# A change to a kernel

A Trainium2 kernel in Tile. Each change is traced through the code before it is run; then its result is given, and at the end why.

## The inputs

From the reference program:

~~~python
D_MODEL = 1024
BATCH = 1
SEQ = 512
DEPTH = 1
PLE_DIM = 256
D_RG = D_MODEL // 2
RG_BLOCKS = 8
RG_BLOCK = D_RG // RG_BLOCKS
CONV_WIDTH = 4
RG_C = 8.0
D_HG = D_MODEL // 2
HG_HEAD_DIM = 128
HG_HEADS = D_HG // HG_HEAD_DIM
HG_CHUNK = 64
D_MIX = D_RG + D_HG
D_IN = 2 * D_RG + 4 * D_HG
EPS = 1e-6
DEPTH_2 = 4
CTX_LEN = 256
GRID_W = 64
N_MIXERS = 3
N_CONV_LAYERS = (DEPTH_2 + 2) // N_MIXERS
N_RWKV_LAYERS = (DEPTH_2 + 1) // N_MIXERS
N_ATTN_LAYERS = DEPTH_2 // N_MIXERS
CONV_WIDTH_2 = 31
RWKV_HEAD = 64
RWKV_HEADS = D_MODEL // RWKV_HEAD
DECAY_LORA = 64
ICLR_LORA = 64
ATTN_HEAD = 128
ATTN_Q_HEADS = D_MODEL // 64
ATTN_KV_HEADS = ATTN_Q_HEADS // 2
ATTN_GROUP = ATTN_Q_HEADS // ATTN_KV_HEADS
ATTN_QW = ATTN_Q_HEADS * ATTN_HEAD
ATTN_KVW = ATTN_KV_HEADS * ATTN_HEAD
Q_BLOCK = 128
ROPE_THETA = 10000.0
AXIS_DIM = ATTN_HEAD // 2
NORM_EPS = 1e-6
LN_EPS = 1e-5
GN_EPS = 64e-5
_drawn_inputs = setup_inputs
def setup_inputs(seed=0):
    out = dict(first_inputs(seed))
    for name, value in second_inputs(seed + 1).items():
        if name != "x":
            out[name + "_2"] = value
    return out
def setup_inputs(seed=0):
    import zlib
    import numpy as np
    out = dict(_drawn_inputs(seed))
    spreads = {}
    factors = {'conv_b': 2.735,
     'rg_ba': 8.0,
     'rg_bx': 6.442,
     'hg_lb': 8.0,
     'ple_norm_w': 2.824,
     'b_ple_gate': 2.79,
     'norm_g_2': 2.88,
     'conv_db_2': 4.808,
     'conv_ln_g_2': 5.447,
     'conv_ln_b_2': 6.332,
     'rwkv_w1_2': 8.0,
     'rwkv_w2_2': 8.0,
     'rwkv_a0_2': 3.354,
     'rwkv_a1_2': 2.955,
     'rwkv_a2_2': 2.873,
     'rwkv_ln_g_2': 8.0,
     'rwkv_ln_b_2': 8.0,
     'attn_q_g_2': 8.0,
     'attn_k_g_2': 8.0,
     'final_g_2': 2.864}
    for name, (base, spread) in spreads.items():
        noise = np.random.default_rng([zlib.crc32(name.encode()), seed]).standard_normal(out[name].shape)
        drawn = base * np.exp(spread * noise) if base else spread * noise
        out[name] = jnp.asarray(drawn.astype(out[name].dtype))
    for name, factor in factors.items():
        out[name] = (out[name] * factor).astype(out[name].dtype)
    return out
~~~

## The kernel

This version passes the check below. Parts that the changes do not touch are left out, as marked.

~~~python
import math
from contextlib import ExitStack
import numpy as np
import concourse.bass as bass
import concourse.tile as tile
from concourse import mybir
from concourse._compat import with_exitstack
F32 = mybir.dt.float32
F32R = mybir.dt.float32r
AF = mybir.ActivationFunctionType
ALU = mybir.AluOpType
AX = mybir.AxisListType
PSUM = bass.MemoryType.PSUM
DRAM = bass.MemoryType.DRAM
P = 128
D = 1024
T = 512
TC = 256
TA = T + TC
KT = D // P
TILES = [0, 128, 256, 384]
EPS = 1e-6
T3=0
WPRIO = 200
CPRIO = 800
FB=[int(c) for c in "2221122333"]
RB=2
LB=8
BA=[int(c) for c in "0100"]
NE=2
DQ=lambda nc,i: {"s":nc.sync,"a":nc.scalar,"p":nc.gpsimd}["ssss"[i]]
WB=3
AP=[int(c) for c in "11"]
LT=2
MS=9
CB=4
CK=256
HP1=60
# ... lines 39 to 45 stand in the diff
    ("hg_lb", 8), ("hg_norm_w", 1), ("ple_norm_w", 8), ("norm_g_2", 32), ("c_2", 8), ("c_ctx_2", 8),
    ("mod_b_2", 96), ("conv_db_2", 16), ("conv_ln_g_2", 16), ("conv_ln_b_2", 16), ("conv_dw_2", 496),
    ("rwkv_mu_2", 48), ("rwkv_w0_2", 16), ("rwkv_a0_2", 16), ("rwkv_k_k_2", 8), ("rwkv_k_a_2", 8),
    ("rwkv_r_k_2", 8), ("rwkv_ln_g_2", 8), ("rwkv_ln_b_2", 8),
]
COL = {}
_n = 0
for _name, _c in VECS:
    COL[_name] = _n
    _n += _c
NCOL = _n
NGRP = (NCOL + P - 1) // P
class Ctx:
    pass
class K:
    def __init__(self, tc, ins, taps=None):
        self.tc = tc
        self.nc = tc.nc
        self.ins = ins
        self.taps = taps or {}
        self.es = ExitStack()
        self.wprio = WPRIO
    def tap(self, name, ap):
        if name in self.taps:
            self.nc.sync.dma_start(self.taps[name], ap)
    def pool(self, es, name, bufs=1, **kw):
        return es.enter_context(self.tc.tile_pool(name=name, bufs=bufs, **kw))
    def setup(self):
        nc, es = self.nc, self.es
        self.const = self.pool(es, "const")
        self.small = self.pool(es, "small", bufs=3)
        self.open_w(side="right")
        self.ident = self.const.tile([P, P], F32, name="ident")
        self.cols = self.const.tile([P, NCOL], F32, name="cols")
        self.eps6 = self.const.tile([P, 1], F32, name="eps6")
        nc.vector.memset(self.eps6, EPS)
        self.eps5 = self.const.tile([P, 1], F32, name="eps5")
        nc.vector.memset(self.eps5, 1e-5)
        self.inv_d = self.const.tile([P, P], F32, name="inv_d")
        nc.vector.memset(self.inv_d, 1.0 / D)
        self.eps12 = self.const.tile([P, 1], F32, name="eps12")
        nc.vector.memset(self.eps12, 1e-12)
        self.epsg = self.const.tile([P, 1], F32, name="epsg")
        nc.vector.memset(self.epsg, 256e-5)
        self.KC, self.KA, self.NK = KC_OFF, KC_OFF["ka"], KC_OFF["nk"]
    def open_w(self, bufs=WB, **kw):
        self.wes = ExitStack()
        self.wpool = self.pool(self.wes, "wpool", bufs=bufs, **kw)
        self.open_psum()
    def close_w(self):
        self.pes.close()
        self.wes.close()
    def open_psum(self):
        self.pes = ExitStack()
        self.pmm = self.pool(self.pes, "pmm", bufs=6, space=PSUM)
        self.ptr = self.pool(self.pes, "ptr", bufs=2, space=PSUM)
    def open_stream(self, **kw):
        self.ses = ExitStack()
        return self.pool(self.ses, "stream", **kw).tile([P, 4, D], F32, name="X")
    def open_ctx(self, **kw):
        return self.pool(self.ses, "streamc", **kw).tile([P, 2, D], F32, name="XC")
    def mm(self):
        return self.pmm.tile([P, 512], F32, name="mm")
    def close_stream(self):
        self.ses.close()
    def load_cols(self, g0, g1):
        with self.tc.tile_pool(name="colp", bufs=2) as pool:
            self._load_cols(pool, g0, g1)
    def _load_cols(self, pool, g0, g1):
        nc = self.nc
        for g in range(g0, g1):
            r0, r1 = g * P, min(NCOL, (g + 1) * P)
            rows = pool.tile([P, P], F32, name="rows")
            for name, cnt in VECS:
                a, b = max(COL[name], r0), min(COL[name] + cnt, r1)
                if a >= b:
                    continue
                src = self.ins[name]
                nd = len(src.shape)
                if nd > 1:
# ... lines 126 to 134 left out
    def split_w(self, raw, n, eng="act"):
# ... lines 136 to 142 left out
        nc.vector.tensor_tensor(lo[:, :n], raw, hi[:, :n].bitcast(F32), ALU.subtract)
# ... lines 144 to 199 left out
    def normed_T(self, X, gain, pool):
# ... lines 201 to 203 left out
        with self.tc.tile_pool(name="ntw", bufs=1) as work:
# ... lines 205 to 210 left out
            for k in range(KT):
# ... lines 212 to 216 left out
                nc.vector.scalar_tensor_tensor(lo[:, k, :], ps, g, hi[:, k, :].bitcast(F32), ALU.mult, ALU.subtract)
        return hi, lo
    def split_x(self, hi, lo, x, act=False):
# ... lines 220 to 224 left out
        nc.vector.tensor_tensor(lo, x, hi.bitcast(F32), ALU.subtract)
    def first_block(self, X):
        nc, ins = self.nc, self.ins
        with ExitStack() as es:
            big = self.pool(es, "fb")
            mix = big.tile([P, KT, T], F32, name="mix")
            with ExitStack() as es2:
# ... lines 232 to 256 left out
                ab, e, z, z2, acc, c4, c4n = [up.tile([P, 4], F32, name=f"sp{i}") for i in range(7)]
# ... lines 258 to 264 left out
                nc.vector.tensor_scalar(acc, z2, 1.0 / 17.0, 1.0 / 15.0, ALU.mult, ALU.add)
                for q in (13, 11, 9, 7, 5, 3, 1):
                    nc.vector.tensor_tensor(acc, acc, z2, ALU.mult)
                    nc.vector.tensor_scalar(acc, acc, 1.0 / q, None, ALU.add)
                nc.vector.tensor_tensor(acc, acc, z, ALU.mult)
                nc.vector.tensor_scalar(ab, ab, 0.0, None, ALU.max)
                nc.vector.scalar_tensor_tensor(acc, acc, 2.0, ab, ALU.mult, ALU.add)
                nc.vector.tensor_scalar(c4, acc, -4.0, None, ALU.mult)
                nc.vector.tensor_scalar(c4n, acc, 4.0, None, ALU.mult)
# ... lines 274 to 314 left out
                nc.vector.tensor_tensor(e0, l0, m, ALU.subtract)
                nc.vector.tensor_tensor(e1, l1, m, ALU.subtract)
# ... lines 317 to 336 left out
                for hf in range(2):
# ... lines 338 to 375 left out
                    nc.vector.tensor_tensor(b3, blast.unsqueeze(2).to_broadcast([P, 16, 64]), b3, ALU.subtract)
# ... lines 377 to 442 left out
        with ExitStack() as es2:
# ... lines 444 to 449 left out
            for k in range(2):
# ... lines 451 to 454 left out
                nc.vector.tensor_tensor(pl[:, k, :], ps, ph[:, k, :].bitcast(F32), ALU.subtract)
# ... lines 456 to 586 left out
    def residual(self, work, gate, x, t, ns, ps):
        nc = self.nc
        tmp = work.tile([P, 512], F32, name="restmp", bufs=2)
        nc.vector.tensor_tensor(tmp, ps, gate[:, ns], ALU.mult)
        nc.vector.tensor_tensor(x[:, t, ns], x[:, t, ns], tmp, ALU.add)
    def conv_layer(self, i, X, XC):
# ... lines 593 to 606 left out
        with ExitStack() as es:
            es2 = es.enter_context(ExitStack())
            hp = self.pool(es2, "cvh", side="right")
            hh, hl = self.hT_split(segs, gs, sh, hp)
            yp = self.pool(es, "cv")
            sg = yp.tile([P, KT, W], F32, name="sg")
            cv = yp.tile([P, KT, W], F32, name="cvo")
            warm = yp.tile([P, 1], F32, name="warm")
            dwh = yp.tile([P, 32, KT], F32, name="dwh")
            nc.vector.memset(dwh[:, 31, :], 0.0)
            nc.vector.tensor_scalar(dwh.rearrange("p a b -> p (a b)")[:, 0:31 * KT], self.col("conv_dw_2", 248 * j, 248), 0.5, None, ALU.mult)
            dwq = yp.tile([P, 4, 8, KT], F32, name="dwq")
            ps = self.ptr.tile([P, 512], F32, name="tr")
            for g in range(4):
                for q in range(4):
                    nc.tensor.matmul(ps[32 * q:32 * q + 32, 64 * g:64 * g + 64], self.ident[:, 32 * g:32 * g + 32],
                                     dwh[:, q::4, :], start=True, stop=True)
            nc.scalar.activation(dwq.rearrange("p g m k -> p (g m k)"), ps[:, 0:256], AF.Copy)
            id32 = yp.tile([P, 32], F32, name="id32")
            nc.vector.tensor_reduce(id32, self.ident.rearrange("p (g c) -> p c g", g=4), axis=AX.X, op=ALU.add)
            shift = yp.tile([P, W], F32, name="shift")
            sel = yp.tile([P, 2, P], F32, name="lnsel")
            for i in range(2):
                nc.vector.tensor_tensor(sel[:, i, :], self.ident[:, 32 * i:32 * i + 1].to_broadcast([P, P]),
                                        self.ident[:, 64 + 32 * i:65 + 32 * i].to_broadcast([P, P]), ALU.add)
            if ns == 2:
                nc.gpsimd.memset(sg[:, :, 256:272], 0.0)
                nc.gpsimd.memset(shift[:, 256:272], 0.0)
                nc.gpsimd.memset(cv[:, :, 256:272], 0.0)
            sums = [self.mm()]
            if ns == 2:
                sums.insert(0, self.ptr.tile([P, 512], F32, name="tr"))
            for ps in sums:
                nc.tensor.matmul(ps[:, 0:1], self.inv_d, self.inv_d[:, 0:1], start=True, stop=True)
            with es2:
                xh, xl = (lambda k: hh[:, k, :]), (lambda k: hl[:, k, :])
                work = self.pool(es2, "cvw", bufs=2)
                def proj(sec, kt):
                    ps = [self.mm() for _ in range(ns)]
                    self.linear_fm([ps[q][:, :lens[q]] for q in range(ns)], w_in, sec * D + kt * P, xh, xl, spans)
                    return ps
                def gate(kt):
                    ps = proj(2, kt)
                    for q in range(ns):
                        nc.scalar.activation(sg[:, kt, offs[q]:offs[q] + lens[q]], ps[q][:, :lens[q]], AF.Silu)
                def gated(kt):
                    pb, pa = proj(1, kt), proj(0, kt)
                    yp_ = work.tile([P, W + 32], F32, name="ypad", bufs=3)
                    nc.gpsimd.memset(yp_[:, 0:15], 0.0)
                    if ns == 2:
                        nc.gpsimd.memset(yp_[:, 271:287], 0.0)
                    nc.gpsimd.memset(yp_[:, W + 15:W + 32], 0.0)
                    with self.tc.high_priority(offset=CPRIO):
                        for q in range(ns):
                            y = yp_[:, 15 + offs[q]:15 + offs[q] + lens[q]]
                            nc.scalar.activation(y, pb[q][:, :lens[q]], AF.Tanh, scale=0.5)
                            nc.vector.scalar_tensor_tensor(y, y, 1.0, pa[q][:, :lens[q]], ALU.add, ALU.mult)
                    return yp_
                def spread(kt, yp_):
                    w = work.tile([P, 8, 4, 32], F32, name="wst", bufs=1)
                    nc.vector.tensor_tensor(w, dwq[:, :, :, kt].rearrange("p g m -> p m g").unsqueeze(3).to_broadcast([P, 8, 4, 32]),
                                            id32.unsqueeze(1).unsqueeze(1).to_broadcast([P, 8, 4, 32]), ALU.mult)
                    y4 = work.tile([P, 4, W + 28], F32, name="y4", bufs=1)
                    for g in range(4):
                        for q in range(4):
                            nc.sync.dma_start(y4[32 * q:32 * q + 32, g, :], yp_[32 * g:32 * g + 32, q:q + W + 28])
                    return y4, w
                def conv_pe(kt, y4, w):
                    ps = [self.mm() for _ in range(ns)]
                    for q in range(ns):
                        for m in range(8):
                            for g in range(4):
                                nc.tensor.matmul(ps[q][32 * g:32 * g + 32, :lens[q]], w[:, m, g, :],
                                                 y4[:, g, offs[q] + 4 * m:offs[q] + 4 * m + lens[q]], start=m == 0, stop=m == 7)
                    for q in range(ns):
                        sl = slice(offs[q], offs[q] + lens[q])
                        nc.vector.scalar_tensor_tensor(cv[:, kt, sl], ps[q][:, :lens[q]], self.col("conv_db_2", 8 * j + kt),
                                                       shift[:, sl], ALU.add, ALU.subtract)
                def conv_dve(kt, yp_):
                    acc = cv[:, kt, :]
                    nc.vector.tensor_scalar(acc, yp_[:, 0:W], dwh[:, 0, kt:kt + 1], self.col("conv_db_2", 8 * j + kt),
# ... lines 688 to 702 stand in the diff
                        for k in (kt, kt + 1):
                            sq = work.tile([P, 512], F32, name="sq")
                            nc.scalar.activation(sq[:, :lens[q]], cv[:, k, sl], AF.Square)
                            rhs += [cv[:, k, sl], sq[:, :lens[q]]]
                        if kt == KT - 2 and ns == 1:
                            nc.scalar.activation(warm, sq[:, 0:1], AF.Sqrt)
                        for i, x in enumerate(rhs):
                            nc.tensor.matmul(sums[q][32 * i:32 * i + 32, :lens[q]], self.inv_d[:, 0:32], x,
                                             start=kt == 0, stop=kt == KT - 2)
# ... lines 712 to 725 stand in the diff
                        sums_of(kt - 3)
                gate(KT - 2)
                conv_pe(KT - 1, *ops[KT - 1])
                sums_of(KT - 2)
                gate(KT - 1)
            self.wprio = WPRIO
            with ExitStack() as es2:
                op = self.pool(es2, "cvo", side="right")
                hi = op.tile([P, KT, W], F32R, name="cy_hi")
                lo = op.tile([P, KT, W], F32R, name="cy_lo")
                es3 = es2.enter_context(ExitStack())
                work = self.pool(es3, "cvlw", bufs=2)
                mean = work.tile([P, W], F32, name="mean", bufs=1)
                rstd = work.tile([P, W], F32, name="rstd", bufs=1)
                if ns == 2:
                    nc.gpsimd.memset(mean[:, 256:272], 0.0)
                    nc.gpsimd.memset(rstd[:, 256:272], 1.0)
                ssb = work.tile([P, W], F32, name="ssb", bufs=1)
                stat = [[self.mm(), self.mm()] for _ in range(ns)]
                for q in range(ns):
                    sv = ssb[:, offs[q]:offs[q] + lens[q]]
                    nc.scalar.activation(sv, sums[q][:, :lens[q]], AF.Copy)
                    for i in range(2):
                        nc.tensor.matmul(stat[q][i][:, :lens[q]], sel[:, i, :], sv, start=True, stop=True)
                chunks = [(0, 0, CK), (0, CK, 512)] if ns == 1 else [(0, 0, 256), (1, 0, 512)]
                chunks = [(a + offs[q], b + offs[q], stat[q][0][:, a:b], stat[q][1][:, a:b]) for q, a, b in chunks]
                def norm(k, a, b, eng):
                    y = cv[:, k, a:b]
                    eng.tensor_tensor(y, y, mean[:, a:b], ALU.subtract)
                    nc.vector.tensor_tensor(y, y, rstd[:, a:b], ALU.mult)
                    nc.scalar.activation(y, y, AF.Silu, scale=self.col("conv_ln_g_2", 8 * j + k),
                                         bias=self.col("conv_ln_b_2", 8 * j + k))
                    nc.vector.tensor_tensor(y, y, sg[:, k, a:b], ALU.mult)
                    nc.scalar.activation(hi[:, k, a:b], y, AF.Copy)
                    nc.vector.tensor_tensor(lo[:, k, a:b], y, hi[:, k, a:b].bitcast(F32), ALU.subtract)
                for a, b, s1, s2 in chunks:
                    nc.scalar.activation(rstd[:, a:b], s1, AF.Square)
                for a, b, s1, s2 in chunks:
                    nc.vector.tensor_tensor(rstd[:, a:b], s2, rstd[:, a:b], ALU.subtract)
                    nc.scalar.activation(rstd[:, a:b], rstd[:, a:b], AF.Sqrt, bias=self.eps5)
                for a, b, s1, s2 in chunks:
                    nc.scalar.activation(mean[:, a:b], s1, AF.Copy)
                for c, (a, b, s1, s2) in enumerate(chunks):
                    with self.tc.high_priority(offset=HP1 if c == 0 else 0):
                        nc.vector.reciprocal(rstd[:, a:b], rstd[:, a:b])
                        norm(0, a, b, nc.gpsimd)
                for k in range(1, KT):
                    norm(k, 0, W, nc.gpsimd)
                es3.close()
                work = self.pool(es2, "cvrw", bufs=2)
                gates = [self.bcast_cols(op, f"gate{q}", lambda k, s=s: ga[:, k, s:s + 1]) for q, (x, nt, s) in enumerate(segs)]
                tiles = [(q, t) for q, (x, nt, s) in enumerate(segs) for t in range(nt)]
                for nh in range(2):
                    nsl = slice(nh * 512, (nh + 1) * 512)
                    def done(jj, t, ps, nsl=nsl):
                        q, tt = tiles[jj]
                        self.residual(work, gates[q], segs[q][0], tt, nsl, ps)
                    self.linear_tm(w_out, nh * 512, lambda k: hi[:, k, :], lambda k: lo[:, k, :],
                                   [offs[q] + t * P for q, t in tiles], done, last=1 + nh * (LG - 1))
    def final(self, X, out):
        nc = self.nc
        with ExitStack() as es:
            st = self.pool(es, "fin", bufs=2)
            fw = self.bcast_row("fg", self.ins["final_g_2"], st)
            rstd = self.rms_rstd(X, 4, st)
            ov = out.rearrange("o (t p) n -> p (o t) n", p=P)
            for i in range(4):
                nc.vector.scalar_tensor_tensor(X[:, i, :], X[:, i, :], rstd[:, i:i + 1], fw, ALU.mult, ALU.mult)
                nc.sync.dma_start(ov[:, i, :], X[:, i, :])
    def rwkv_layer(self, X, XC):
        nc, ins, tc = self.nc, self.ins, self.tc
        NP, H = 8, 16
        dh = 0.5 * math.exp(-0.5)
        gs, sh, ga = self.modulation(1)
        dram = lambda name, shape: tc.dram_tile(list(shape), F32, name=name)
        xd, xcd = dram("x_spill", (P, 4, D)), dram("xc_spill", (P, 2, D))
        k_d, rn_d = dram("k_d", (NP, P, TA)), dram("rn_d", (H, TA))
        r_d = dram("r_d", (NP, P, TA))
        f_d, ar_d = [[dram(f"{n}{d}_d", (12, P, NP, 2, 64)) for d in range(2)] for n in ("f", "ar")]
        pc_d = dram("pc_d", (2, P, NP, 12))
# ... lines 806 to 865 left out
        def lerped(n, first=False):
            his, los = [], []
            for k in range(KT):
                if first:
                    nc.gpsimd.tensor_tensor(xx[:, k, :], h[:, k, 0:WH], h[:, k, 2:WH + 2], ALU.add)
                    nc.vector.scalar_tensor_tensor(xx[:, k, :], xx[:, k, :], 0.5, h[:, k, 1:WH + 1], ALU.mult, ALU.subtract)
# ... lines 872 to 875 left out
        def low_rank():
            for nm, n, outs in (("rwkv_w1_2", 1, t1), ("rwkv_a1_2", 4, a1)):
# ... lines 878 to 899 left out
                for d in range(2):
                    nc.scalar.activation(outs[d][hs[0]], hi[hs[d]].bitcast(F32), AF.Copy)
                    nc.vector.tensor_tensor(outs[d][hs[1]], t[hs[d]], hi[hs[d]].bitcast(F32), ALU.subtract)
# ... lines 903 to 993 left out
        def features(p):
            lw = []
            for src in (w2, a2):
# ... lines 997 to 1002 left out
                nc.vector.tensor_tensor(wl, w32[hs[0]], wh[hs[0]].bitcast(F32), ALU.subtract)
# ... lines 1004 to 1331 left out
        for nh in range(2):
# ... lines 1333 to 1335 left out
            def done_v(j, t, ps, nh=nh, lnb=lnb):
# ... lines 1337 to 1345 left out
                nc.vector.tensor_tensor(vc, p3, bc(m), ALU.subtract)
# ... lines 1347 to 1380 left out
        with ExitStack() as es:
# ... lines 1382 to 1387 left out
            for t in early + late:
# ... lines 1389 to 1395 left out
                for q in range(2):
# ... lines 1397 to 1402 left out
                    nc.vector.tensor_tensor(lo[:, 4 * q:4 * q + 4, rows], p3, hv.bitcast(F32), ALU.subtract)
# ... lines 1404 to 1418 left out
    def attn_layer(self, X, XC):
# ... lines 1420 to 1426 left out
        with ExitStack() as esl:
# ... lines 1428 to 1439 left out
            def split(hi, lo, x):
                nc.gpsimd.tensor_scalar(hi, x, 1.0, 1.0, ALU.mult, ALU.mult)
                (nc.gpsimd if AP[0] else nc.vector).tensor_tensor(lo, x, hi.bitcast(F32), ALU.subtract)
# ... lines 1443 to 1554 left out
            with ExitStack() as es:
# ... lines 1556 to 1592 left out
                def probs(hd, kt):
# ... lines 1594 to 1599 left out
                    nc.vector.tensor_tensor(u.tl, pt, u.th.bitcast(F32), ALU.subtract)
                def values(hd, kt, th, tl):
# ... lines 1602 to 1607 left out
                    if kt == 5:
# ... lines 1609 to 1614 left out
                        for a, n, hi, lo in parts(hd):
                            nc.scalar.activation(hi, g4[:, a:a + n], AF.Copy)
                            (nc.gpsimd if AP[1] else nc.vector).tensor_tensor(lo, g4[:, a:a + n], hi.bitcast(F32), ALU.subtract)
# ... lines 1618 to 1638 left out
            with ExitStack() as es:
                op = self.pool(es, "ato", side="right")
                work = self.pool(es, "atow", bufs=2, side="right")
                gate = self.bcast_cols(op, "agate", lambda k: ga[:, k, 0:1])
                for nh in range(2):
                    nsl = slice(nh * 512, (nh + 1) * 512)
                    self.linear_tm(w_out, nh * 512, lambda k: Gated(k, 0), lambda k: Gated(k, 1), TILES,
                                   lambda j, t, ps, nsl=nsl: self.residual(work, gate, X, j, nsl, ps), kts=16,
# ... lines 1647 to 1763 left out
~~~

## The check

Each version is built for the chip and then run in the instruction-level simulator with its race detector on. The run must end, and the outputs must be finite and agree with the reference within bounds. A version can fail by a data race, a semaphore race, a deadlock, NaN or inf, wrong values, a read of memory that it has not written, or a refusal by the build. The simulator fills memory that was never written with NaN and refuses most reads of bytes that still belong to an earlier tile. Tile gives a tile its slot at its first write; tiles of one tag take their slots in the order in which the code first writes them, while other ready work may be reordered; a deadlock over slots is found when the kernel is built.

## Change 1, to the kernel above

~~~diff
--- before.py
+++ after.py
@@ -39,7 +39,6 @@
 LG=2
 EXP=[int(c) for c in "0001"]
 NAS=[[int(c) for c in x] for x in "00001121200000 00000101000000 00000010100000".split()]
-GL=2
 PEK=((2,4,6,7),(3,6,7))
 VECS = [
     ("norm_mix_w", 8), ("conv_w", 16), ("conv_b", 4), ("rg_ba", 4), ("rg_bx", 4), ("rg_lambda", 4),
@@ -688,15 +687,16 @@
                                             ALU.mult, ALU.add)
                     for tap in range(1, 31):
                         nc.vector.scalar_tensor_tensor(acc, yp_[:, tap:tap + W], dwh[:, tap, kt:kt + 1], acc, ALU.mult, ALU.add)
-                    if kt:
+                    if kt > 1:
                         nc.vector.tensor_tensor(acc, acc, shift, ALU.subtract)
-                def shift_of(kt):
-                    acc = cv[:, kt, :]
+                def first_shift():
+                    acc = cv[:, 0, :]
                     for q in range(ns):
                         ps, sl = self.mm(), slice(offs[q], offs[q] + lens[q])
                         nc.tensor.matmul(ps[:, :lens[q]], self.inv_d, acc[:, sl], start=True, stop=True)
                         nc.scalar.activation(shift[:, sl], ps[:, :lens[q]], AF.Copy, scale=float(KT))
-                    nc.vector.tensor_tensor(acc, acc, shift, ALU.subtract)
+                    for kt in range(2):
+                        nc.vector.tensor_tensor(cv[:, kt, :], cv[:, kt, :], shift, ALU.subtract)
                 def sums_of(kt):
                     for q in range(ns):
                         rhs, sl = [], slice(offs[q], offs[q] + lens[q])
@@ -712,14 +712,14 @@
                 on_pe, ops, self.wprio = PEK[ns - 1], {}, CPRIO
                 for kt in range(KT):
                     yp_ = gated(kt)
-                    if kt == 1:
-                        shift_of(0)
+                    if kt == 2:
+                        first_shift()
                     if kt in on_pe:
                         ops[kt] = spread(kt, yp_)
                     else:
                         conv_dve(kt, yp_)
-                    if kt >= GL:
-                        gate(kt - GL)
+                    if kt == 1 or kt > 2:
+                        gate(max(0, kt - 2))
                     if kt - 1 in on_pe:
                         conv_pe(kt - 1, *ops[kt - 1])
                     if kt % 2 and kt > 2:
~~~

### Trace

1. The diff, in order.
   - Hunk 1 removes the module constant `GL=2`.
   - Hunk 2a changes `if kt:` to `if kt > 1:` before the in-place subtraction of `shift` in `conv_dve`. It touches `cv[:, kt, :]` and `shift`.
   - Hunk 2b replaces `shift_of(kt)` with `first_shift()`. It touches `cv[:, 0:2, :]`, `shift`, one `mm` PSUM tile per segment, and `inv_d`.
   - Hunk 3a moves the call from `kt == 1` to `kt == 2`, after `gated(2)`.
   - Hunk 3b changes the gate schedule from `kt >= GL` with `gate(kt - GL)` to `kt == 1 or kt > 2` with `gate(max(0, kt - 2))`. It touches `sg[:, kt, :]`, `mm` tiles and the weight stream.

2. Does anything still name `GL`? The printed uses were `if kt >= GL:` and `gate(kt - GL)`, and both go. `last=1 + nh * (LG - 1)` names `LG`, which stays as `LG=2`. Lines left out cannot be checked, and no printed line needs `GL`.

3. Gate coverage, by hand:
   - kt=0: neither condition holds, so no gate.
   - kt=1: `max(0, -1)` = 0, so gate(0).
   - kt=2: no gate.
   - kt=3: gate(1). kt=4: gate(2). kt=5: gate(3). kt=6: gate(4). kt=7: gate(5).
   - After the loop, the unchanged lines run `gate(KT - 2)` = gate(6) and `gate(KT - 1)` = gate(7).

   Each of 0 to 7 runs exactly once, so all eight rows of `sg` are written before `norm` reads `sg[:, k, a:b]`. With ns=2 the gap columns 256:272 are still zeroed by the gpsimd memset.

4. Which path do tiles 0 and 1 take? `PEK=((2,4,6,7),(3,6,7))`, so for ns=1 and ns=2 alike kt=0 and kt=1 go through `conv_dve`. Each writes all W columns of `cv[:, kt, :]`, first by `tensor_scalar` and then by 30 taps. Neither now subtracts `shift`, since 0 and 1 fail `kt > 1`. The loop `for kt in range(2)` in `first_shift` then subtracts it once from each. No tile is skipped or shifted twice.

5. Is `shift` written before every reader? `first_shift()` is called at kt=2 before `spread` or `conv_dve`.
   - ns=1: tile 2 is on PE. Its `conv_pe(2)`, which reads `shift[:, sl]`, is issued at kt=3. Tiles 3 and 5 use `conv_dve` and read it at kt=3 and kt=5. Tiles 4, 6 and 7 are evacuated in later trips.
   - ns=2: `conv_dve(2)` runs in trip 2 itself, right after the `first_shift()` call, and subtracts the finished values. Tile 3 is evacuated at kt=4.

   With ns=2, `shift[:, 256:272]` is memset to 0 and the ACT copies fill the two segments, so the full-width subtraction reads written bytes. With ns=1 the single segment fills it. The dependency of these reads on the ACT writes is traced by Tile because they follow in code order.

6. Could the mean be taken from a changed tile? The matmul reads `acc[:, sl]` with `acc = cv[:, 0, :]`. All segments' matmuls come before the subtraction loop, and tile 0 is still unshifted at that point because `conv_dve(0)` does not subtract. The result is 8 * (1/1024) * the sum over 128 partitions, which is the old value. The subtraction of tile 0 writes what the matmul read; that write-after-read is between DVE and PE on a traced tile, and gets a semaphore.

7. Is the inner name `kt` harmful? It is local to `first_shift`, so the caller's loop variable stays 2, and the following `if kt in on_pe` tests 2. The closure reads `cv`, `shift`, `offs`, `lens` and `ns`, all defined before the call.

8. Does `sums_of` see shifted data? The first call is at kt=3 (`kt % 2 and kt > 2`), as `sums_of(0)`. It reads `cv[:, 0]` and `cv[:, 1]`. Both subtractions were issued in trip 2. The later calls are `sums_of(2)` at kt=5, `sums_of(4)` at kt=7 and `sums_of(6)` after the loop. Tiles 2 and 3 are ready at kt=5: for ns=2, `conv_pe(3)` came at kt=4. Tiles 4 and 5 are done by kt=7.

9. Slots of tag `mm`: 6 buffers, one kept by `sums` for the whole phase, 5 left. Worst case is ns=2.
   - Trip 1: gated(1) takes 4 and is released by tanh and `scalar_tensor_tensor`. gate(0) takes 2, released by Silu.
   - Trip 2: gated(2) takes 4, then first_shift takes 2, each released by its ACT copy.

   The first_shift matmul waits on conv_dve(0), issued two trips earlier, and conv_dve(0) waits on nothing held by a later `mm` tile. Every release depends only on instructions earlier in code order, so no cycle appears.

10. Slots of `ypad`: 3 buffers. yp_(0), yp_(1) and yp_(2) fill them in trips 0 to 2. yp_(3) needs one of these slots to be released, for example yp_(0)'s when conv_dve(0) is finished, and that reads yp_(0), `dwh` and the `conv_db_2` column. Moving the shift later does not lengthen a `ypad` lifetime, since the subtraction does not read it. `y4` and `wst` have one buffer: spread(7) waits for conv_pe(6), issued later in the same trip. Between the two stands only gate(5), in the old and new schedule alike. It uses `mm`, weights and `sg`, none of which needs spread(7).

11. Weight stream: `linear_fm` is left out. The visible calls request section 2, tile 0 earlier, then gated(2) and gated(3), then gate(1). Each call names its own column offset `sec * D + kt * P`, and no printed line depends on the previous pattern of calls.

12. Operand legality: the new subtraction has SBUF fp32 inputs and output over all 128 partitions, all starting at partition 0. It therefore meets none of the different-quadrant trouble that the Trainium skill's VectorE page describes. The PSUM tile stays within a bank: at most 512 fp32 columns, a closed single-matmul group read by ScalarE after it. By the skill's PSUM page, two engines accessing one bank at the same time is the danger; here the tile has a bank of its own, and ScalarE reads it after the matmul.

13. Weighing: the riskiest new access is the read of unshifted-then-shifted `cv[:, 1, :]` by `sums_of(0)`. It is closed by `for kt in range(2)` in `first_shift`, issued in trip 2 before trip 3. The residue of doubt is the unseen weight code and its order of requests. The forecast is that this reordering gives the same values and ends normally.

Verdict before the run: it passes the check (chance of passing: 94 in 100).

### Result

The version passed the check. It also gave the right result on a Trainium2 chip.

## Why change 1 passed

A near version read memory that it had not written, or went out of bounds:

~~~text
RuntimeError: Attempt to read data for sbuf tensor shift_3111 (id: 357) accessed memory that's potentially conflicting with
  - hT_lo_2407 (line 202, 
~~~

From that version to this one:

~~~diff
--- before.py
+++ after.py
@@ -688,13 +688,14 @@
                     for tap in range(1, 31):
                         nc.vector.scalar_tensor_tensor(acc, yp_[:, tap:tap + W], dwh[:, tap, kt:kt + 1], acc, ALU.mult, ALU.add)
-                    if kt:
+                    if kt > 1:
                         nc.vector.tensor_tensor(acc, acc, shift, ALU.subtract)
-                def shift_of(kt):
-                    acc = cv[:, kt, :]
+                def first_shift():
+                    acc = cv[:, 0, :]
                     for q in range(ns):
                         ps, sl = self.mm(), slice(offs[q], offs[q] + lens[q])
                         nc.tensor.matmul(ps[:, :lens[q]], self.inv_d, acc[:, sl], start=True, stop=True)
                         nc.scalar.activation(shift[:, sl], ps[:, :lens[q]], AF.Copy, scale=float(KT))
-                    nc.vector.tensor_tensor(acc, acc, shift, ALU.subtract)
+                    for kt in range(2):
+                        nc.vector.tensor_tensor(cv[:, kt, :], cv[:, kt, :], shift, ALU.subtract)
                 def sums_of(kt):
                     for q in range(ns):
@@ -713,5 +714,5 @@
                     yp_ = gated(kt)
                     if kt == 2:
-                        shift_of(0)
+                        first_shift()
                     if kt in on_pe:
                         ops[kt] = spread(kt, yp_)
~~~

Moving the first shift from `kt == 1` to `kt == 2` puts it after trip 1. Both `PEK` tuples send tile 1 through `conv_dve`, so under the old guard `if kt:` that call reads all of `shift` in trip 1, before the ACT copies in `first_shift` write it. The guard `if kt > 1:` removes that read. The loop `for kt in range(2)` then subtracts `shift` from tiles 0 and 1 once each, after the copies and before `sums_of(0)` at kt=3. Every other reader comes later: `conv_dve(2)` runs after the call for ns=2, and `conv_pe(2)` comes at kt=3 for ns=1.

The near version kept `if kt:` and called `shift_of(0)` at `kt == 2`. Its tile 1 subtraction read `shift` before its contents were computed. The message names a read of `shift_3111` that conflicts with `hT_lo_2407`: the bytes still counted as the older tile's. The part shown does not name the reading instruction; in the printed code the subtraction in `conv_dve(1)` is the only read of `shift` before `shift_of(0)` writes it.

The rule comes from the check: a tile gets its slot at its first write, and most reads of bytes that still belong to an earlier tile are refused. In the earlier passing kernel, `shift_of(0)` at `kt == 1` stood before `conv_dve(1)`. This version also gave the right result on a chip; the near version on a chip is not run.

The trace in hindsight. The forecast was right. Step 4 decided it: tiles 0 and 1 both take `conv_dve`, both fail `kt > 1`, and each is subtracted once in `first_shift`. Step 5 covered the remaining readers of `shift`, and step 8 the order before `sums_of(0)`. Step 13 named the `cv[:, 1, :]` read by `sums_of(0)` as the riskiest access; the near run shows that the read of `shift` for tile 1 was the closer danger, which step 4 had already closed. Steps 2 and 11 touched left-out lines: the pass settles that no hidden use of `GL` broke this run and that the changed order of weight requests built and ran.

To carry over. When the producer of a shared tile moves to a later loop trip, list every reader in the trips it moved past, guards included, and check that each is removed or deferred and still done exactly once.
